# A change to a kernel

A Trainium2 kernel in raw Bass. Each change is traced through the code before it is run; then its result is given, and at the end why.

## The inputs

From the reference program:

~~~python
D_MODEL = 1024
BATCH = 1
SEQ = 512
DEPTH = 2
HEAD_DIM = 64
A_Q_HEADS = 8
A_KV_HEADS = 2
WINDOW = 128
ROPE_DIM = HEAD_DIM // 4
ROPE_THETA = 500000.0
B_HEADS = 4
B_DK = 64
B_DV = 64
C_HEADS = 4
C_DK = 64
C_DV = 64
CONV_WIDTH = 4
CHUNK = 64
D_FF = -(-8 * D_MODEL // (3 * 256)) * 256
D_MIX = A_Q_HEADS * HEAD_DIM + B_HEADS * B_DV + C_HEADS * C_DV
C_CONV_CH = C_HEADS * (2 * C_DK + C_DV)
IN_SIZES = (A_Q_HEADS * HEAD_DIM, A_KV_HEADS * HEAD_DIM, A_KV_HEADS * HEAD_DIM,
            B_HEADS * B_DK, B_HEADS * B_DK, B_HEADS * B_DV, B_HEADS * B_DV,
            C_CONV_CH, C_HEADS * C_DV, C_HEADS, C_HEADS)
D_IN = sum(IN_SIZES)
NORM_EPS = 1e-6
GRID_W = 64
CTX_LEN = 256
A_HEADS = 8
A_HEAD_DIM = 64
ROPE_THETA_2 = 10000.0
Q_BLOCK = 128
B_HEAD_DIM = 128
B_CHUNK = 128
B_CONV = 3
POOL_WINDOWS = (2, 4, 8, 16)
POOL_GROUP = D_MODEL // 4
N_EXPERTS = 16
EC_FACTOR = 2
D_EXPERT = 1024
A_Q = A_HEADS * A_HEAD_DIM
A_KV = A_KV_HEADS * A_HEAD_DIM
def setup_inputs(seed=0):
    out = dict(first_inputs(seed))
    for name, value in second_inputs(seed + 1).items():
        if name != "x":
            out[name + "_2"] = value
    return out
def setup_inputs(seed=0):
    import zlib
    import numpy as np
    out = dict(_drawn_inputs(seed))
    spreads = {}
    factors = {'attn_q_norm': 8.0,
     'attn_k_norm': 8.0,
     'attn_sinks': 8.0,
     'hgrn_out_norm': 5.556,
     'gdn_out_norm': 7.043,
     'ctx_2': 3.091,
     'g_norm1_2': 8.0,
     'g_norm2_2': 6.673,
     'g_qnorm_2': 8.0,
     'g_knorm_2': 8.0,
     'g_hnorm_2': 8.0,
     'g_final_2': 2.965}
    for name, (base, spread) in spreads.items():
        noise = np.random.default_rng([zlib.crc32(name.encode()), seed]).standard_normal(out[name].shape)
        drawn = base * np.exp(spread * noise) if base else spread * noise
        out[name] = __import__('jax').numpy.asarray(drawn.astype(out[name].dtype))
    for name, factor in factors.items():
        out[name] = (out[name] * factor).astype(out[name].dtype)
    return out
~~~

## The kernel

This version passes the check below. Parts that the changes do not touch are left out, as marked.

~~~python
from contextlib import ExitStack
import numpy as np
import concourse.bass as bass
from concourse import mybir
ALU = mybir.AluOpType
ACT = mybir.ActivationFunctionType
F32 = mybir.dt.float32
I32 = mybir.dt.int32
F32R = mybir.dt.float32r
AX = mybir.AxisListType
P = 128
D = 1024
KB = D // P
T = 512
NT = T // P
TC = 256
# ... lines 17 to 19 left out
E = 16
CAP = 2 * T // E
# ... lines 22 to 30 left out
PROJ_PANELS = ((14, 15), (20, 21), (16, 17), (12, 13), (18, 19), (8, 9), (0, 1), (2, 3), (4, 5), (22,), (6, 7), (10, 11))
# ... lines 32 to 43 left out
def constants():
# ... lines 45 to 71 left out
    half = 8
# ... lines 73 to 76 left out
    first = {}
# ... lines 78 to 143 left out
        self.weights, self.layer, self.v, self.cond, self.to = weights, layer, v, cond, to
# ... lines 145 to 161 left out
SIGNALS = {
    "x_in": "DMA: x has landed", "const_in": "DMA: constants, parameters, tables, positions",
    "pos_in": "DMA: the positions again", "stored": "DMA: the output is in DRAM",
    "stage": "an engine is through with a stage",
    "act_step": "ScalarE: its last linked instruction is done", "dve_step": "VectorE: its last linked instruction is done",
    "panel_used": "TensorE: a panel of the ring is free",
    "lb": "VectorE: difference of the bounds' logits", "lb_exp": "ScalarE: its exponential",
    "cond_exp": "ScalarE: exp(-c)", "cond": "VectorE: silu(c), repeated",
    "mod_row": "TensorE: a modulation vector as four rows", "mod_sb": "ScalarE: those rows in SBUF",
    "mod_tr": "TensorE: the rows turned to columns", "mod_ready": "VectorE: a modulation vector as columns",
    "half_used": "TensorE: the upper halves of a panel may be replaced", "hi": "ScalarE: the upper halves of a panel or block", "lo": "VectorE: its lower halves",
    "sq": "ScalarE: squares of a block", "sq_sum": "TensorE: the sums of squares so far",
    "sq_acc": "VectorE: squares of several blocks added up",
    "rstd": "ScalarE: reciprocal root of the mean square", "xn": "VectorE: a normalised block",
    "h": "ScalarE: a block of the modulated norm", "lin": "TensorE: a block of a projection",
    "proj": "ScalarE: that block in SBUF", "y": "TensorE: a block of the mixer's output", "y_used": "VectorE: added to x",
    "gn_sq": "ScalarE: squares", "gn_sum": "TensorE: their sums over a head", "gn_rstd": "ScalarE: reciprocal root",
    "gn": "VectorE: a block normalised by head", "gated": "VectorE: times its gate", "trig": "VectorE: angles", "trig_sb": "ScalarE: their sines",
    "rot": "TensorE: the rotated halves", "roped": "VectorE: a block with rope",
    "krep_pad": "VectorE: zeros before the first key",
    "krep": "TensorE: a k head in both halves", "krep_sb": "ScalarE: in SBUF",
    "vt": "TensorE: v by tokens", "vt_sb": "ScalarE: in SBUF",
    "score": "TensorE: a head's scores", "smax": "VectorE: masked, and their maxima", "pexp": "ScalarE: exponentials",
    "w_mixed": "VectorE: a head's output by tokens, normalised", "probT": "TensorE: turned", "probT_sb": "ScalarE: in SBUF",
    "att": "TensorE: a head's output", "e_att": "TensorE: the output of a pair of heads", "e_out": "VectorE: in SBUF",
    "e_recip": "VectorE: reciprocal sums", "e_rows": "TensorE: two heads' reciprocal sums along the free dimension",
    "b_z": "VectorE: clamped logits", "b_ez": "ScalarE: exp(-z)", "b_f": "VectorE: forget gates", "b_lf": "ScalarE: their logs",
    "b_qk": "VectorE: a level's q and k", "b_score": "TensorE: a head's scores", "b_acc": "VectorE: taken where they hold",
    "b_far": "TensorE: scores between the halves of a chunk", "b_far_sb": "ScalarE: in SBUF",
    "b_spread": "ScalarE: the scores of a chunk's halves, by columns",
    "b_diff": "VectorE: distance to the level's middle", "b_decay": "ScalarE: its decay", "b_qd": "VectorE: distance to the chunk's end",
    "b_v": "TensorE: v by tokens", "b_v_sb": "ScalarE: in SBUF", "b_kd": "VectorE: decayed q and k",
    "b_kdT": "TensorE: k by tokens", "b_kdT_sb": "ScalarE: in SBUF", "b_state": "VectorE: the state before a chunk",
    "b_ds": "TensorE: what a chunk adds", "b_out": "TensorE: the output",
    "conv": "VectorE: a convolved block", "conv_done": "ScalarE: its silu",
    "g_gates": "TensorE: the gates by tokens", "g_gates_sb": "ScalarE: in SBUF, exp(-b), exp(a_log)",
    "g_v": "TensorE: v by tokens", "g_v_raw": "ScalarE: in SBUF", "g_sum": "VectorE: a + dt", "g_ln": "ScalarE: log(1 + exp(-|a|))",
    "g_g": "VectorE: log decays", "g_cum": "TensorE: their sums", "g_cols": "ScalarE: in SBUF",
    "g_rows": "TensorE: a head's sums along the free dimension", "g_eg": "ScalarE: their exponentials",
    "g_diffs": "VectorE: their differences", "g_diff": "VectorE: clamped", "g_decay": "ScalarE: decays",
    "g_kdiff": "VectorE: distance to the chunk's end", "g_kdf": "ScalarE: its decay", "g_brows": "TensorE: a head's beta rows",
    "g_kb": "VectorE: k beta", "g_k": "TensorE: k by tokens", "g_k_sb": "ScalarE: in SBUF",
    "g_score": "TensorE: a head's products", "g_acc": "VectorE: with decay", "g_y": "VectorE: the first level's inverse",
    "g_t": "TensorE: it, turned", "g_t_sb": "ScalarE: in SBUF", "g_al": "VectorE: a level's blocks of two heads",
    "g_x": "TensorE: A T", "g_x_sb": "ScalarE: in SBUF", "g_dy": "TensorE: X^T Y", "g_dt": "TensorE: T X",
    "g_yt": "VectorE: Y of a level", "g_tt": "VectorE: T of a level",
    "g_state": "VectorE: the state before a chunk", "w_att": "TensorE: a head's output by tokens", "g_r": "TensorE: k S", "g_rhs": "VectorE: weighted scores",
    "g_vn": "TensorE: tokens of a pair of experts", "g_ds": "TensorE: a state, or what makes the first ones",
    "g_uw": "TensorE: a chunk's U and W", "g_uw_act": "ScalarE: in SBUF", "g_uw_dve": "VectorE: in SBUF",
    "g_qw": "TensorE: a pair's scores against W", "g_out": "TensorE: a pair's output",
    "gu": "TensorE: a block of gate, then of up", "ff_exp": "ScalarE: silu(gate)", "ff": "VectorE: silu(gate) up",
    "down": "TensorE: a block of the output", "down_x": "VectorE: added to x",
    "ctx_in": "DMA: the context and the layer's tables", "pool_in": "DMA: the pooling tables",
    "lin_c": "TensorE: a block of the context's projection", "proj_c": "ScalarE: in SBUF",
    "m_gates": "TensorE: gates by tokens", "m_raw": "ScalarE: in SBUF", "m_tok": "TensorE: a tile of v or k by tokens",
    "m_tok_sb": "ScalarE: in SBUF", "m_sp": "VectorE: gates with bias", "m_ln": "ScalarE: log(1 + exp(-|f|))",
    "m_lf": "VectorE: log forget gates", "m_b": "TensorE: their sums", "m_b_sb": "ScalarE: in SBUF",
    "m_a": "VectorE: input gates less the sums", "m_turned": "TensorE: log weights by rows, or back",
    "m_cm": "VectorE: running maxima over a tile", "m_prevs": "VectorE: the maximum before each tile", "m_M": "VectorE: a token's maximum, negated",
    "m_rows": "TensorE: a step's masked maxima, on all partitions",
    "m_cols": "VectorE: a step's exponents", "m_ws": "ScalarE: weights of keys and of the state",
    "m_exp": "ScalarE: weights", "m_qk": "TensorE: q k", "m_w": "VectorE: weighted scores",
    "m_wi": "ScalarE: it, weighted", "m_inter": "TensorE: q against the state",
    "m_num": "TensorE: scores against v", "m_kw": "ScalarE: weighted keys", "m_ds": "TensorE: what a step adds",
    "m_state": "VectorE: the state after a step", "m_ss": "VectorE: sums of squares", "m_rs": "ScalarE: reciprocal roots",
    "m_h": "VectorE: normalised output", "m_hT": "TensorE: a head of it by features",
    "r_w": "VectorE: router weights with the norm's scale; its shift's share",
# ... lines 229 to 236 stand in the diff
    "e_act": "VectorE: silu(gate) up", "aT": "TensorE: turned", "aT_sb": "ScalarE: in SBUF",
    "e_down": "TensorE: a pair's output", "y_sb": "ScalarE: gated, upper halves", "y_lo": "VectorE: lower halves", "pooled": "VectorE: a pooled group",
}
TAKES = {
    "b_far": "b_v", "b_far_sb": "b_v_sb", "b_spread": "b_v_sb",
# ... lines 242 to 250 stand in the diff
}
def build(nc, args, out, par):
    a = args
    general, first_t, even_t, pool_t = (packed(t)[1] for t in constants())
    with ExitStack() as ctx:
        sizes = {"ring": RING * PANEL, "consts": general["freq"][1], "stage_tables": pool_t["count16"][1],
                 "params": par["final"][1], "x": KB * T, "h": KB * T, "mix": KB * T, "proj": 23 * T, "work": 15 * T,
# ... lines 258 to 265 left out
        proj_all, work, small = (plain[n] for n in ("proj", "work", "small"))
        proj = proj_all[:, :].rearrange("p (k t) -> p k t", k=23)
        ps = ctx.enter_context(nc.psum_tensor("ps", [P, 8, 512], F32))
# ... lines 269 to 271 left out
        def const(name):
            return consts[:, general[name][0]:general[name][1]]
        def table(where, name):
            return stage_tables[:, where[name][0]:where[name][1]]
        def param(name, k=None):
            lo, hi = par[name]
            return params[:, lo:hi] if k is None else params[:, lo + k:lo + k + 1]
# ... lines 279 to 285 left out
        mod = cut(small, 64, 96, w=2, v=6, k=8)
        coef = cut(small, 160, 32, w=4, k=8)
        stats = small[:, 192:640]
# ... lines 289 to 293 left out
        ones, ident, halves = const("ones"), const("ident"), const("halves")
        def two(buffer, at):
# ... lines 296 to 298 left out
        def m_parts(base, v):
            whole = v.rearrange("p i e -> p (i e)")
            six, two_ = 6 * (P + 1), 8 * (P + 1)
            return ((ps[:, base:base + 2, 0:six // 2], whole[:, 0:six].rearrange("p (b f) -> p b f", b=2)),
                    (ps[:, base + 2, 0:two_ - six], whole[:, six:two_]))
# ... lines 304 to 306 left out
        sq, rstd = two(work, 1024), two(work, 2048)
        sq_mix, sq_proj, sq_work = (cut(v, at, KB * T, k=KB, t=T) for v, at in ((proj_all, 4096), (proj_all, 0), (work, 0)))
        sq_h = h
        cos_t, sin_t = work[:, 0:T], work[:, T:2 * T]
        rope_a, rope_b = two(work, 3072), two(work, 4096)
        gn_sq, gn_rstd = sq, two(work, 6144)
        out_sq, out_rstd = two(work, 4096), two(work, 5120)
        krep = work[:, 5120:5120 + 2 * 640].rearrange("p (g t) -> p g t", g=2)
        prob = hbuf[:, 0:2048].rearrange("p (i n k) -> p i n k", i=2, n=4)
        probT = cut(hbuf, 2048, 1024, j=8, q=P)
        vtok, w_tok = cut(hbuf, 3072, 512, n=4, f=P), cut(work, 0, 2048, n=4, f=T)
        positions = work[:, 7168:7680].bitcast(I32)
        trig_a, trig_k = work[:, 4096:4608], work[:, 4608:5120]
        conv_dst = two(work, 3072)
        in_sq, in_rstd, rope_tmp = two(work, 3072), proj[:, 10:12, :], work[:, 7168:7680]
        log_f = two(work, 4096)
        b_cum, b_e, b_d = (two(hbuf, 1024 * i) for i in range(3))
        b_qk = (two(hbuf, 3072), two(work, 0))
        b_near, b_far = (cut(work, at, 1024, s=2, g=8, t=64) for at in (1024, 2048))
        def uw_of(c):
            return g_uw[:, :, c * 256:c * 256 + 256].rearrange("p u (h e) -> p h u e", h=4)
# ... lines 328 to 330 left out
        b_vt, b_kdt = cut(work, 3072, 1024, c=4, f=256), cut(work, 4096, 1024, c=4, f=256)
        b_s, b_tmp = (cut(work, at, 768, c=3, b=2, e=P) for at in (5120, 5888))
        g_Ac, g_Ar, g_Tc, g_Yc = (cut(work, 1024 * i, 1024, g=16, t=64) for i in range(4))
        g_Xc, g_Y = cut(proj_all, 2048, 1024, g=16, t=64), four(work, 4096)
        g_Yq = g_Y.rearrange("p h (c u t) -> p (h c) u t", u=2, t=64)
        g_vt, g_kdt = cut(proj_all, 4096, 1024, c=4, f=256), cut(proj_all, 5120, 1024, c=4, f=256)
        g_kb = two(proj_all, 9216)
        g_qk, g_L = four(hbuf, 0), four(hbuf, 2048)
        g_al = (cut(proj_all, 3072, 1024, g=16, t=64), cut(hbuf, 2048, 1024, g=16, t=64))
        g_eg = two(proj_all, 1024)
        g_a, g_dg = (cut(work, at, 256, c=2, b=2, e=64) for at in (7168, 7424))
        g_s = cut(work, 6144, 384, c=3, b=2, e=64)
        gate_sq = two(work, 2048)
        apart = proj_all[:, 1536:1536 + 2 * 5120].rearrange("p (u f) -> p u f", u=2)
        g_uw, g_vk = apart[:, :, 1536:2560], apart[:, :, 2560:3584]
# ... lines 346 to 349 left out
        g_g, g_beta, g_gt, g_tot, g_kdf, g_last = (stats[:, 64 + 16 * i:80 + 16 * i] for i in range(6))
        g_sp = stats[:, 160:224]
        x_ctx = cut(proj_all, 0, 2048, k=KB, t=TC)
        hc_lo, hc_hi = cut(work, 0, 2048, k=KB, t=TC), cut(work, 2048, 2048, k=KB, t=TC)
        block_hi = [cut(work, at, 1024, k=KB, n=P) for at in (4096, 5120)]
        e_sq, e_rstd, c_sq = two(proj_all, 14 * T), two(proj_all, 16 * T), cut(proj_all, 10 * T, 2048, k=KB, t=TC)
        c_rstd = cut(proj_all, 18 * T, T, b=2, t=TC)
        e_dst, c_dst = two(proj_all, 16 * T), cut(proj_all, 2 * T, T, b=2, t=TC)
        e_in_sq, e_in_rstd = e_dst, two(proj_all, 14 * T)
        def ctx_proj(i):
            if 2 <= i < 8:
                return work[:, 6144 + (i - 2) * TC:6144 + (i - 1) * TC]
# ... lines 362 to 366 left out
        e_prob, e_probT = cut(work, 0, 3072, i=4, k=768), cut(work, 3072, 1536, i=2, j=6, q=P)
        e_den = stats[:, 64:96]
        m_kt, m_vt = cut(hbuf, 0, 3072, j=6, f=T), cut(work, 0, 6 * 516, j=6, h=4, e=P + 1)
        m_z, m_h = cut(work, 3096, 8 * (P + 1), i=8, e=P + 1), cut(work, 4128, 2048, j=4, f=T)
        m_wT = [cut(proj_all, at, 1024, i=8, t=P) for at in (0, 2048)]
        m_tmp = [cut(buffer, at, 8 * (P + 1), i=8, e=P + 1) for buffer, at in ((proj_all, 7168), (work, 6176))]
        m_kw = [cut(proj_all, at, 1024, i=8, t=P) for at in (1024, 7168)]
        m_max, m_negM = [hbuf[0:64, at:at + 256] for at in (3072, 3328)], hbuf[0:64, 3584:3712]
        m_raw = stats[:, 336:432]
        m_a, m_prev = (cut(stats, at, 64, d=2, n=32) for at in (0, 336))
        m_ig, m_lf, m_b, m_ws, m_tot = (cut(stats, 96 + 48 * i, 48, d=2, n=24) for i in range(5))
# ... lines 378 to 384 stand in the diff
        x_scale, x_shift = (cut(small, at, KB, j=4, kk=2) for at in (0, KB))
        h_tok, sel = cut(mixflat, 0, 4096, n=4, f=D), cut(work, 0, 4096, n=4, c=D)
        x_sel, e_act = cut(work, 4096, 1024, k=KB, c=P), work[:, 5120:6144]
        selT, r_gates = cut(hbuf, 0, 4096, i=8, t=T), stats[:, 428:436]
        y_hi, y_lo = (cut(proj_all, 0, 8192, i=4, u=2, d=D)[:, :, u, :] for u in range(2))
# ... lines 390 to 427 left out
        def expert_panels(l):
            expert_start.append(len(panels))
            for e in range(0, E, 2):
                for w in ("w_exp_gate", "w_exp_up", "w_exp_down"):
                    for j in range(4):
                        for s in range(2):
                            if e == E - 2 and w == "w_exp_down":
# ... lines 435 to 441 left out
        for s, blocks in enumerate(EVEN_PANELS):
# ... lines 443 to 456 left out
        for n in range(len(panels)):
            layers = [l for l in range(2) if 8 <= n - expert_start[l] < 12 * E]
            open_ = list(range(RING))
# ... lines 460 to 471 left out
        def slot(n):
            _, k, width = panels[n]
            if seat[n] >= RING:
                where, start, _ = SPARE[seat[n] - RING]
                if where == "act":
                    whole = proj_all[:, start:start + width]
# ... lines 478 to 508 left out
            def link(ins):
                count[0] += 1
                ins.then_inc(sem[name], 1)
                eng.wait_ge(sem[name], count[0])
# ... lines 513 to 515 left out
        def _(sp):
            for n, (src, k, width) in enumerate(panels):
                if follows[n] is not None:
                    sp.wait_ge(sem["panel_used"], follows[n] + 1)
                elif seat[n] >= RING:
                    l = int(n >= expert_start[1])
                    where = SPARE[seat[n] - RING][0]
                    if where == "gates":
                        sp.wait_ge(sem["r_thr"], l + 1)
                    else:
                        sp.wait_ge(sem["r_logits"], l + 1)
                dst = slot(n).rearrange("p k n -> p (k n)") if n in runs else slot(n)
                sp.dma_start(dst, src).then_inc(slot_in[seat[n]], 16)
# ... lines 529 to 531 left out
        def _(pe):
            due = Due(sem)
            at, free, splits = [0], [0], [0]
            def mm(o, lhsT, rhs, start, stop, signal=None, **kw):
                i = pe.matmul(o, lhsT, rhs, start=start, stop=stop, **kw)
                if signal:
                    i.then_inc(sem[signal], 1)
                elif free[0]:
                    i.then_inc(sem["panel_used"], free[0])
                    free[0] = 0
# ... lines 542 to 545 left out
            def turn(o, i, signal=None, n=P):
                t = pe.transpose(o, i, ident[0:n, 0:n])
                if signal:
                    t.then_inc(sem[signal], 1)
# ... lines 550 to 627 left out
            def project_in():
# ... lines 629 to 637 left out
                for i, b in enumerate(PROJ_ORDER):
                    width = P if b < 22 else 8
                    at_ = next(blocks for blocks in PROJ_PANELS if b in blocks).index(b)
# ... lines 641 to 820 left out
            def delta(l):
# ... lines 822 to 859 left out
                pe.wait_ge(*due("g_k_sb"))
# ... lines 861 to 921 left out
                def of(v, c, b, s):
# ... lines 923 to 930 left out
                for c, signal in ((1, "g_uw_dve"), (2, "g_uw_act")):
                    pe.wait_ge(*due(signal))
# ... lines 933 to 938 left out
                pe.wait_ge(*due("g_uw_dve"))
# ... lines 940 to 993 left out
            def barrier():
                pe.drain().then_inc(sem["stage"], 1)
                pe.wait_ge(*due("stage", 3))
            def project_even():
# ... lines 998 to 1008 left out
                for i, b in enumerate(EVEN_ORDER):
# ... lines 1010 to 1012 left out
                    _, at_, width = even_blocks[i]
# ... lines 1014 to 1113 left out
            def mlstm():
# ... lines 1115 to 1122 left out
                def log_rows(step):
                    tiles = (step, M_BACK[step])
                    for d, mask in enumerate(("mask_b", "mask_f")):
                        mm(ps[:, d, :].rearrange("p (h t) -> p h t", h=4), ident,
                           table(even_t, mask).unsqueeze(1).to_broadcast([P, 4, P]), True, False)
                        for hd in range(4):
                            row = 32 * d + 4 * tiles[d] + hd
                            mm(ps[:, d, hd * P:hd * P + P], ident[0:64, row:row + 1].to_broadcast([64, P]), m_negM,
                               False, hd == 3, "m_rows" if d and hd == 3 else None)
                for what in range(2):
                    for j in range(6):
                        if what or j >= 4:
                            pe.wait_ge(*due("m_tok_sb"))
                        for b in range(4):
# ... lines 1137 to 1139 left out
                            turn(ps[:, j % 4 if what == 0 else (j + 2) % 4, b * P:b * P + P], src, "m_tok" if b == 3 else None)
# ... lines 1141 to 1144 left out
                for d, which in enumerate(("upto", "from")):
                    mm(ps[:, 6, d * 32:d * 32 + 24], const(which), m_lf[:, d, :], True, True)
                    mm(ps[:, 6, 64 + d * 32:64 + d * 32 + 24], ones, m_lf[:, d, :], True, True, "m_b" if d else None)
                vector(1, 5)
                pe.wait_ge(*due("m_a"))
                turn(ps[0:64, 7, 0:P], m_a.rearrange("p d n -> p (d n)"), "m_turned")
# ... lines 1151 to 1153 left out
                mm(ps[:, 7, P:P + 64], m_max_rows.to_broadcast([64, P]), ident[0:64, 0:64], True, True, "m_turned")
                vector(2, 0)
                pe.wait_ge(*due("m_prevs"))
                turn(ps[0:64, 6, 192:192 + P], m_prev.rearrange("p d n -> p (d n)"), "m_turned")
                pe.wait_ge(*due("m_M"))
                turn(ps[:, 7, 320:384], m_negM, "m_turned", 64)
# ... lines 1160 to 1195 left out
                for hd in range(4):
                    for j in range(4):
                        turn(ps[:, 2 + hd, j * P:j * P + P], m_h[:, j, hd * P:hd * P + P], "m_hT" if j == 3 else None)
            def experts(l):
                pe.wait_ge(*due("r_w"))
                for k in range(KB):
                    for n in range(NT):
                        mm(ps[32 * n:32 * n + 32, 2, 0:P], r_w[:, k * E:k * E + 32],
# ... lines 1204 to 1222 stand in the diff
                            pe.wait_ge(*due("r_tok_sb"))
# ... lines 1224 to 1253 stand in the diff
                        w = [panel(), panel()]
                        for kk in range(2):
                            k = 2 * j + kk
                            for half in range(2):
                                for e in range(2):
                                    s = slice(e * 64, e * 64 + 64)
# ... lines 1260 to 1265 stand in the diff
                           "r_slots" if n == NT - 1 else None)
                combined, added, filled = [0], [0], {}
                def claim(bank):
                    if filled.get(bank, -1) >= added[0]:
                        pe.wait_ge(*due("down_x", filled[bank] + 1 - added[0]))
                        added[0] = filled[bank] + 1
                def combine(pairs, m, bank):
                    claim(bank)
                    for p in pairs:
                        s = slice(m * P, m * P + P)
                        mm(ps[:, bank, :], rounded(y_hi[:, p % 4, s]), rounded(selT[:, p, :]), p == pairs[0], False)
                        mm(ps[:, bank, :], rounded(y_lo[:, p % 4, s]), rounded(selT[:, p, :]), False, p == pairs[-1],
                           "down" if p == pairs[-1] else None)
# ... lines 1279 to 1289 stand in the diff
                        turn_selection(gate_tiles[p][0], 6)
                    sources, blocks = combining.get(p, ((), ()))
                    for m in blocks[:2]:
                        combine(sources, m, 6 + m % 2)
                    for bank in (2, 3):
                        claim(bank)
                    if p == 0:
                        pe.wait_ge(*due("r_gates"))
                    pair(2, x_sel, "e_up")
# ... lines 1299 to 1301 left out
                    if p < 7:
                        for bank in (6, 7):
                            claim(bank)
                        gather(p + 1)
# ... lines 1306 to 1308 left out
                    if p < 7:
                        slot_gates(p + 1)
                    for k in range(KB):
                        at_ = k // 2 * 2 * P
                        some = e_act[:, k * P:k * P + P] if p == 7 else e_act[:, at_ + k % 2:at_ + 2 * P:2]
                        turn(ps[:, k // 4, k % 4 * P:k % 4 * P + P], some, "aT" if k % 4 == 3 else None)
# ... lines 1315 to 1320 left out
                    if p < 7:
                        pair(4, e_actT, "e_down", (0, 2), "aT_sb")
# ... lines 1323 to 1403 left out
        def _(act):
# ... lines 1405 to 1410 left out
            def to(signal, ins):
                ins.then_inc(sem[signal], 1)
            def barrier():
                act.drain().then_inc(sem["stage"], 1)
                act.wait_ge(*due("stage", 3))
# ... lines 1416 to 1463 left out
            def squares(of, signal=None, blocks=range(KB)):
                for k in blocks:
                    if signal:
                        act.wait_ge(*due(signal))
# ... lines 1468 to 1592 left out
            def delta(l):
# ... lines 1594 to 1605 left out
                act.wait_ge(*due("g_cum"))
# ... lines 1607 to 1629 left out
                act.wait_ge(*due("g_k"))
# ... lines 1631 to 1636 left out
                def copy_half(signal, v, half, rows=slice(0, P)):
                    act.wait_ge(*due(signal))
# ... lines 1639 to 1650 left out
                for c in (0, 2):
                    act.wait_ge(*due("g_uw", 2 if c else 1))
# ... lines 1653 to 1658 left out
            def swiglu(l):
# ... lines 1660 to 1674 left out
                for n in range(2, down_panels):
                    act.wait_ge(*due("half_used"))
# ... lines 1677 to 1683 left out
                if l == 0:
                    act.wait_ge(*due("half_used"))
# ... lines 1686 to 1775 left out
            def attention():
                for i in range(4):
                    act.wait_ge(*due("krep"))
                    g, c = i // 2, i % 2
                    dst = e_krep[:, g, 0:TC] if c else e_krep[:, g, TC:TC + T]
# ... lines 1781 to 1801 left out
            def mlstm():
# ... lines 1803 to 1851 left out
                to("m_rs", f(stats[:, 16:32], stats[:, 16:32], ACT.Exp, scale=-0.5))
                split_panel()
                split_mix(0, 4)
            def experts(l):
                act.wait_ge(*due("r_logits"))
                to("r_raw_sb", f(r_raw, ps[:, 2, 0:P], ACT.Copy))
                act.wait_ge(*due("r_sub"))
# ... lines 1859 to 1876 stand in the diff
                        for k in range(4 * half, 4 * half + 4):
                            i = f(x_sel[:, k, :], ps[:, 6 + half, k % 4 * P:k % 4 * P + P], ACT.Identity,
                                  scale=x_scale[:, k // 2, k % 2:k % 2 + 1], bias=x_shift[:, k // 2, k % 2:k % 2 + 1])
                        to("x_sel_sb", i)
                selected()
                for p in range(8):
                    act.wait_ge(*due("e_gate"))
                    to("e_exp", f(e_tmp, ps[:, 0:2, :].rearrange("p b f -> p (b f)"), ACT.Silu))
# ... lines 1885 to 1908 left out
            def layer(l):
# ... lines 1910 to 1912 left out
                norm(h, coef[:, 0, :], mod[:, 0, 0, :], mix)
# ... lines 1914 to 1925 left out
                norm(h, coef[:, 1, :], mod[:, 0, 3, :], mix)
# ... lines 1927 to 1929 left out
            act.dma_start(stage_tables[:, 0:first_t["band0"][1]], a["first"]).then_inc(sem["const_in"], 16)
# ... lines 1931 to 1979 left out
        def _(dve):
            due = Due(sem)
            link = make_link(dve, "dve_step")
            tt, ts, stt = dve.tensor_tensor, dve.tensor_scalar, dve.scalar_tensor_tensor
            def to(signal, ins):
                ins.then_inc(sem[signal], 1)
            def barrier():
                dve.drain().then_inc(sem["stage"], 1)
                dve.wait_ge(*due("stage", 3))
# ... lines 1989 to 2004 left out
            def mod_column(plan, n, late=False):
# ... lines 2006 to 2008 left out
                turned = ps[:, at[0], at[1]:at[1] + 256].rearrange("p (j r) -> p j r", j=2)
# ... lines 2010 to 2094 left out
            def columns_out(plan, i, bank):
                vec = plan[i]
                dve.wait_ge(*due("mod_tr"))
                turned = ps[:, bank, 256:512].rearrange("p (j g r) -> p g j r", j=2, g=4)
# ... lines 2099 to 2123 left out
            def hgrn(l):
# ... lines 2125 to 2138 left out
                def gather(n):
                    if n == 1:
                        return
                    dve.wait_ge(*due("b_score"))
                    s = ps[:, n % 2 * 2:n % 2 * 2 + 2, :].rearrange("p s (g t) -> p (s g) t", t=64)
                    o = b_near.rearrange("p s g t -> p (s g) t")
                    if n == 0:
                        to("b_acc", tt(o, s, b_mask[:, 0:1, :].to_broadcast([P, 16, 64]), ALU.mult))
                    else:
                        to("b_acc", dve.copy_predicated(o, b_mask[:, n - 1:n, :].bitcast(I32).to_broadcast([P, 16, 64]), s))
                    dve.wait_ge(*due("b_acc"))
# ... lines 2150 to 2183 left out
            def project_in(l):
                def convolve(b):
                    src, dst = proj[:, 14 + b, :], conv_dst[:, b % 2, :]
# ... lines 2187 to 2240 left out
            def delta(l):
# ... lines 2242 to 2256 left out
                dve.wait_ge(*due("g_ln"))
# ... lines 2258 to 2263 left out
                dve.wait_ge(*due("g_cols"))
# ... lines 2265 to 2299 left out
                dve.wait_ge(*due("g_kdf"))
                link(tt(g_be, g_be, g_beta, ALU.mult))
                dve.wait_ge(*due("g_k_sb"))
# ... lines 2303 to 2345 left out
                for c in (1, 3):
                    dve.wait_ge(*due("g_uw", 2))
                    to("g_uw_dve", dve.tensor_copy(uw_of(c), uw_sums(c)))
# ... lines 2349 to 2407 left out
            def add(gate, m, bank, signal, done):
                dve.wait_ge(*due(signal))
# ... lines 2410 to 2414 left out
            def swiglu(gate, l):
                for jj in range(FB // 2):
# ... lines 2417 to 2419 left out
                    dve.wait_ge(*due("ff_exp", 2))
# ... lines 2421 to 2545 left out
            def mlstm():
# ... lines 2547 to 2574 left out
                src, dst = m_max
                link(dve.tensor_copy(src[:, 64:192], ps[0:64, 7, 0:P]))
                for k in (1, 2, 4, 8, 16, 32, 64):
                    tt(dst[0:32, 64:192], src[0:32, 64:192], src[0:32, 64 - k:192 - k], ALU.max)
                    link(tt(dst[32:64, 64:192], src[32:64, 64:192], src[32:64, 64 + k:192 + k], ALU.max))
                    src, dst = dst, src
# ... lines 2581 to 2630 left out
                for step in range(2, 6):
# ... lines 2632 to 2645 left out
                    link(stt(out=m_u, in0=n, scalar=-1.0, in1=n, op0=ALU.mult, op1=ALU.max))
# ... lines 2647 to 2649 left out
                    if step >= 4:
                        link(tt(tmp[:, :, 0:P], tmp[:, :, 0:P], m_u.unsqueeze(2).to_broadcast([P, 8, P]), ALU.mult))
                    for d in range(2):
# ... lines 2653 to 2656 left out
                        else:
                            i = tt(o, part, m_u[:, 4 * d:4 * d + 4].unsqueeze(2).to_broadcast([P, 4, P]), ALU.mult)
# ... lines 2659 to 2661 left out
                to("m_ss", dve.tensor_reduce(stats[:, 0:16], sqr.rearrange("p j (h e) -> p (j h) e", h=4), AX.X, ALU.add))
                for i in (4, 5):
                    columns_out(plan, i, i - 4)
                dve.wait_ge(*due("m_rs"))
                hs = m_h.rearrange("p j (h e) -> p (j h) e", h=4)
                to("m_h", tt(hs, hs, stats[:, 16:32].unsqueeze(2).to_broadcast([P, 16, P]), ALU.mult))
# ... lines 2668 to 2670 left out
                for hd in range(4):
                    dve.wait_ge(*due("m_hT"))
                    i = stt(out=mix[:, 4 + hd, :], in0=ps[:, 2 + hd, :], scalar=param("hnorm", hd), in1=g[:, hd, :],
                            op0=ALU.mult, op1=ALU.mult)
                link(i)
            def experts(gate, l):
                logits = ps[:, 1, 0:P].rearrange("p (n e) -> p n e", n=4)[:, :, 0:E]
                def rows16(v):
                    return v.unsqueeze(2).to_broadcast([P, 4, E])
                dve.wait_ge(*due("r_turned"))
                link(dve.tensor_copy(r_rstd, ps[:, 5, 0:512:P]))
                link(tt(r_aff, logits, rows16(r_rstd), ALU.mult))
                link(tt(r_aff, r_aff, ps[:, 3, 0:E].unsqueeze(1).to_broadcast([P, 4, E]), ALU.add))
                link(dve.tensor_reduce(r_max, r_aff, AX.X, ALU.max))
                to("r_sub", tt(r_aff, r_aff, rows16(r_max), ALU.subtract))
                dve.wait_ge(*due("r_exp"))
                link(dve.tensor_reduce(r_max, r_aff, AX.X, ALU.add))
                link(dve.reciprocal(r_max, r_max))
                to("r_aff", tt(r_aff, r_aff, rows16(r_max), ALU.mult))
# ... lines 2690 to 2714 stand in the diff
                        s = sel[:, n, lo * CAP:hi * CAP].rearrange("p (e c) -> p e c", e=e)
                        i = tt(s, const("iota").unsqueeze(1).to_broadcast([P, e, CAP]),
                               r_slot[:, n, lo:hi].unsqueeze(2).to_broadcast([P, e, CAP]), ALU.is_equal)
                    to("r_marks", i)
                choose(0, 2)
                choose(2, E)
                dve.wait_ge(*due("r_marks", 2))
                def lower_output(p, banks, s):
                    dve.wait_ge(*due("y_sb"))
                    to("y_lo", stt(out=rounded(y_lo[:, p % 4, s]), in0=ps[:, banks, :].rearrange("p b f -> p (b f)"),
                                   scalar=r_gates[:, p:p + 1], in1=rounded(y_hi[:, p % 4, s]),
                                   op0=ALU.mult, op1=ALU.subtract))
                def slot_gates(p):
                    dve.wait_ge(*due("r_slots"))
                    for r, e in ((slice(0, 64), 2 * p), (slice(64, P), 2 * p + 1)):
                        i = dve.tensor_copy(r_gates[r, p:p + 1], ps[r, 3, e:e + 1])
                    to("r_gates", i)
                slot_gates(0)
                for p in range(8):
# ... lines 2734 to 2739 left out
                    dve.wait_ge(*due("e_exp"))
                    dve.wait_ge(*due("e_up"))
                    to("e_act", tt(e_act, e_tmp, ps[:, 2:4, :].rearrange("p b f -> p (b f)"), ALU.mult))
                    if p < 7:
                        slot_gates(p + 1)
# ... lines 2745 to 2753 left out
            def pooling(gate):
                pad = cut(work, 0, 8 * (T + 2 * PAD), i=8, t=T + 2 * PAD)
                for g, w in enumerate(POOLS):
# ... lines 2757 to 2770 left out
                    c = table(pool_t, f"count{w}").unsqueeze(1).to_broadcast([P, 2, T])
                    m = proj[:, 8 + 2 * g:10 + 2 * g, :]
                    link(stt(out=m, in0=s[:, :, lo:lo + T], scalar=1.0 / w, in1=u, op0=ALU.mult, op1=ALU.subtract))
# ... lines 2774 to 2783 left out
            def layer(l):
# ... lines 2785 to 2794 left out
                project_out(mod[:, 0, 2, :], l)
# ... lines 2796 to 2798 left out
                swiglu(mod[:, 0, 5, :], l)
# ... lines 2800 to 2804 left out
            for n in range(2):
                mod_column(PLANS["start"], n)
            due("sq", KB)
            coefficient(0, param("norm_mix0"), 1)
            lower_panels()
            barrier()
# ... lines 2811 to 2817 stand in the diff
                             coef[:, 1, :].unsqueeze(2).to_broadcast([P, KB, E]), ALU.mult))
# ... lines 2819 to 2824 stand in the diff
            conditions("even")
            due("sq", KB)
            norms_even()
            project_even()
            barrier()
            attention()
# ... lines 2831 to 2833 left out
            project_out(mod[:, 0, 2, :])
# ... lines 2835 to 2837 left out
            link(tt(coef[:, 3, :], mod[:, 1, 2, :], param("s_pool"), ALU.mult))
# ... lines 2839 to 2843 left out
            pooling(coef[:, 3, :])
            moe_layer(1)
            dve.wait_ge(*due("rstd"))
            for k in range(KB):
                to("xn", stt(out=h[:, k, :], in0=x[:, k, :], scalar=param("final", k), in1=rstd[:, 0, :],
                             op0=ALU.mult, op1=ALU.mult))
_INS = ["xT", "positions", "general", "first", "even", "pool", "params", "ada_w", "w_in", "w_out", "w_gate", "w_up",
        "w_down", "ctxT", "w_mod", "w_in_even", "w_out_even", "w_in_odd", "w_pool_grp", "w_exp_gate", "w_exp_up",
        "w_exp_down"]
def arrays(a):
    f = np.ascontiguousarray
    c = dict(zip(("general", "first", "even", "pool"), (packed(t)[0] for t in constants())))
    c["params"] = f(np.concatenate(list(parameters(a).values()), 1))
# ... lines 2857 to 2875 left out
~~~

## The check

Each version is built for the chip and then run in the instruction-level simulator with its race detector on. The run must end, and the outputs must be finite and agree with the reference within bounds. A version can fail by a data race, a semaphore race, a deadlock, NaN or inf, wrong values, a read of memory that it has not written, or a refusal by the build. The simulator fills memory that was never written with NaN and refuses most reads of bytes that still belong to an earlier tile.

## Change 1, to the kernel above

~~~diff
--- before.py
+++ after.py
@@ -229,8 +229,9 @@
     "r_logits": "TensorE: router logits of x by experts", "r_raw_sb": "ScalarE: in SBUF", "r_spread": "TensorE: scale and shift in the order of the gathered features", "r_turned": "TensorE: logits by tokens",
     "r_sub": "VectorE: less their maxima", "r_exp": "ScalarE: exponentials",
     "r_tok": "TensorE: x by tokens, half a tile", "r_tok_sb": "ScalarE: in SBUF", "r_aff": "VectorE: affinities",
-    "r_affT": "TensorE: turned", "r_affT_sb": "ScalarE: in SBUF", "r_thr": "VectorE: each expert's 64th largest",
-    "r_thr_rows": "TensorE: on all partitions", "r_thr_sb": "ScalarE: in SBUF", "r_marks": "VectorE: marks to be counted",
+    "r_affT": "TensorE: turned", "r_affT_sb": "ScalarE: in SBUF", "r_thr": "VectorE: sorted lists of two halves of an expert's tokens, then its 64th largest",
+    "r_fold": "TensorE: the second half's list, reversed, beside the first",
+    "r_thr_rows": "TensorE: on all partitions", "r_marks": "VectorE: marks to be counted",
     "r_count": "TensorE: their running counts", "r_slots": "TensorE: affinities of a slot's token",
     "r_gates": "VectorE: a slot's gate", "selT": "TensorE: a tile's selection, turned", "selT_sb": "ScalarE: in SBUF", "x_sel": "TensorE: a pair's tokens", "x_sel_sb": "ScalarE: in SBUF",
     "e_gate": "TensorE: a pair's gates", "e_up": "TensorE: its ups", "e_exp": "ScalarE: silu(gate)",
@@ -242,9 +243,9 @@
     "gated": "b_z",
     "e_recip": "e_out", "e_att": "g_r", "e_rows": "g_r", "m_sp": "b_z", "m_cols": "b_f", "m_ss": "b_qd", "r_sub": "g_diff",
     "m_raw": "b_ez", "m_ln": "b_lf", "m_b_sb": "g_gates_sb", "m_ws": "b_decay", "hi": "g_decay",
-    "m_rs": "g_kdf", "r_exp": "g_ln", "r_affT_sb": "g_cols", "r_thr_sb": "g_k_sb", "e_exp": "ff_exp",
+    "m_rs": "g_kdf", "r_exp": "g_ln", "r_affT_sb": "g_cols", "e_exp": "ff_exp",
     "m_gates": "g_gates", "m_tok": "b_v", "m_b": "b_kdT", "m_rows": "g_t", "m_inter": "g_t", "m_cm": "m_a", "m_prevs": "m_a", "m_M": "m_a", "m_wi": "m_kw", "m_exp": "m_kw", "r_tok": "g_v",
-    "r_affT": "g_cum", "r_thr_rows": "g_k", "half_used": "g_k", "x_sel": "g_vn", "g_uw": "g_vn", "g_uw_dve": "g_rhs",
+    "r_affT": "g_cum", "r_thr_rows": "r_count", "r_fold": "r_count", "half_used": "g_k", "x_sel": "g_vn", "g_uw": "g_vn", "g_uw_dve": "g_rhs",
     "r_raw_sb": "vt_sb", "r_turned": "b_score", "m_turned": "b_score", "m_ds": "b_ds", "m_qk": "g_r", "w_att": "g_r", "m_num": "g_score",
     "m_w": "g_rhs", "r_w": "r_marks", "m_lf": "g_g", "m_h": "b_kd",
     "m_state": "b_state", "krep_pad": "b_kd", "r_slots": "b_score",
@@ -378,7 +379,9 @@
         m_end, m_dec, m_floor, m_wi = m_ig, m_lf, m_b, cut(stats, 400, 48, d=2, n=24)
         m_u, m_prev_rows, m_max_rows = stats[:, 64:72], stats[0:64, 88:89], stats[0:64, 89:90]
         r_aff, r_gt, r_eq, r_sel, r_slot, r_tmp = (cut(stats, 64 * i, 64, n=4, e=E) for i in range(6))
-        r_top, r_need, r_max, r_thr = stats[:, 384:392], stats[:, 392:408], stats[:, 408:412], stats[:, 412:428]
+        r_marks, r_thr = stats[:, 64:192], stats[:, 384:385]
+        r_need, r_max, r_less = stats[:, 392:408], stats[:, 408:412], stats[:, 412:428]
+        r_top, r_cand = work[:, 7424:7488], work[:, 7488:7552]
         r_affT, r_thr_rows, r_raw = two(work, 6144), work[:, 7168:7296], work[:, 7296:7424]
         r_w, r_shift, r_part = proj_all[:, 11264:11408], cut(proj_all, 11424, 128, k=KB, e=E), proj_all[:, 11408:11424]
         r_rstd = stats[:, 436:440]
@@ -1204,19 +1207,20 @@
                            x[:, k, n * P:n * P + P], k == 0, k == KB - 1, "r_logits" if n == NT - 1 and k == KB - 1 else None)
                 pe.wait_ge(*due("r_w"))
                 mm(ps[:, 3, 0:E], ones, r_part, True, True)
-                for v, of in enumerate((coef[:, 1, :], mod[:, l, 3, :])):
-                    for kk in range(2):
-                        for s in range(2):
-                            at_ = 128 + 8 * v + 4 * kk
-                            mm(ps[64 * s:64 * s + 64, 3, at_:at_ + 4], ident[:, kk:P:2], of[:, s:KB:2], True, True,
-                               "r_spread" if v and kk and s else None)
                 pe.wait_ge(*due("r_raw_sb"))
                 for n in range(NT):
                     turn(ps[:, 5, n * P:n * P + P], rstd[:, 0, n * P:n * P + P])
                 turn(ps[:, 1, 0:P], r_raw, "r_turned")
+                for v, of in enumerate((coef[:, 1, :], mod[:, l, 3, :])):
+                    for kk in range(2):
+                        for s in range(2):
+                            at_ = 8 * v + 4 * kk
+                            mm(ps[64 * s:64 * s + 64, 0, at_:at_ + 4], ident[:, kk:P:2], of[:, s:KB:2], True, True,
+                               "r_spread" if v and kk and s else None)
                 pe.wait_ge(*due("r_aff"))
-                for n in range(NT):
-                    turn(ps[0:E, 1, n * P:n * P + P], r_aff[:, n, :], "r_affT" if n == NT - 1 else None)
+                for n in range(2):
+                    turn(ps[0:2 * E, 1, n * P:n * P + P], r_aff[:, 2 * n:2 * n + 2, :].rearrange("p n e -> p (n e)"),
+                         "r_affT" if n else None)
                 for n in range(NT):
                     for half in range(2):
                         if n:
@@ -1224,30 +1228,31 @@
                         for j in range(4):
                             k = half * 4 + j
                             turn(ps[:, 4 + half, j * P:j * P + P], x[:, k, n * P:n * P + P], "r_tok" if j == 3 else None)
-                due("r_tok_sb", 2)
+                pe.wait_ge(*due("r_thr"))
+                mm(ps[0:E, 2, 0:CAP], ident[0:2 * E, E:2 * E], r_top[0:2 * E, ::-1], True, True, "r_fold")
                 pe.wait_ge(*due("r_thr"))
                 turn(ps[:, 2, 0:E], r_thr_rows[0:E, :], "r_thr_rows", E)
-                for marks in (r_eq, r_sel):
-                    pe.wait_ge(*due("r_marks"))
-                    mm(ps[:, 3, 0:64], const("upto"), marks.rearrange("p n e -> p (n e)"), True, False)
-                    for n in range(1, NT):
-                        mm(ps[:, 3, n * E:64], ones, marks.rearrange("p n e -> p (n e)")[:, 0:64 - n * E], False,
-                           marks is r_sel and n == NT - 1, "r_count" if marks is r_sel and n == NT - 1 else None)
-                    if marks is r_eq:
-                        mm(ps[:, 3, 0:64].rearrange("p (n e) -> p n e", n=4), ones,
-                           r_need.unsqueeze(1).to_broadcast([P, 4, E]), False, True, "r_count")
+                pe.wait_ge(*due("r_marks"))
+                counts = ps[:, 3, 0:2 * 64].rearrange("p (v f) -> p v f", v=2)
+                marks = r_marks.rearrange("p (v f) -> p v f", v=2)
+                mm(ps[:, 3, 0:2 * 64], const("upto"), r_marks, True, False)
+                for n in range(1, NT):
+                    mm(counts[:, :, n * E:64], ones, marks[:, :, 0:64 - n * E], False, False)
+                for v, whole in enumerate((r_less, r_need)):
+                    mm(counts[:, v, :].rearrange("p (n e) -> p n e", n=4), ones,
+                       whole.unsqueeze(1).to_broadcast([P, 4, E]), False, v == 1, "r_count" if v else None)
                 def turn_selection(n, bank):
                     for p in range(8):
                         turn(ps[:, bank + p // 4, p % 4 * P:p % 4 * P + P], sel[:, n, p * P:p * P + P],
                              "selT" if p == 7 else None)
-                def gather(p):
-                    for m in range(KB):
+                def gather(p, blocks=range(KB)):
+                    for m in blocks:
                         for n in range(NT):
                             at_ = m // 2 * 2 * P
                             mm(ps[:, 6 + m // 4, m % 4 * P:m % 4 * P + P], h_tok[:, n, at_ + m % 2:at_ + 2 * P:2],
                                sel[:, n, p * P:p * P + P], n == 0, n == NT - 1,
                                "x_sel" if m % 4 == 3 and n == NT - 1 else None)
-                def pair(banks, lhs, signal, arriving=(), source=None):
+                def pair(banks, lhs, signal, arriving=(), source=None, late=()):
                     for j in range(4):
                         if j in arriving:
                             pe.wait_ge(*due(source))
@@ -1260,6 +1265,8 @@
                                     mm(ps[s, banks + half, :], lhs[:, k, s], w[e][:, kk, half * 512:half * 512 + 512],
                                        k == 0, k == KB - 1, signal if k == KB - 1 and half and e else None)
                         free[0] += 2
+                        if j == 0 and late:
+                            gather(0, late)
                 def slot_gates(p):
                     for n in range(NT):
                         mm(ps[:, 3, 0:E], sel[:, n, p * P:p * P + P], r_aff[:, n, :], n == 0, n == NT - 1,
@@ -1279,11 +1286,13 @@
                     filled[bank] = combined[0]
                     combined[0] += 1
                 pe.wait_ge(*due("r_marks"))
-                gather(0)
-                pe.wait_ge(*due("r_marks"))
-                slot_gates(0)
+                pe.wait_ge(*due("r_tok_sb", 2))
+                gather(0, range(0, 6))
                 for p in range(8):
-                    pair(0, x_sel, "e_gate", (0, 2), "x_sel_sb")
+                    pair(0, x_sel, "e_gate", (0, 2), "x_sel_sb", () if p else range(6, KB))
+                    if p == 0:
+                        pe.wait_ge(*due("r_marks"))
+                        slot_gates(0)
                     if p:
                         pe.wait_ge(*due("y_lo"))
                     if p in gate_tiles:
@@ -1859,18 +1868,16 @@
                 to("r_exp", f(r_aff, r_aff, ACT.Exp))
                 act.preload_act_table_set("silu_and_others")
                 act.wait_ge(*due("r_affT"))
-                to("r_affT_sb", f(r_affT[0:E, 0, :], ps[0:E, 1, :], ACT.Copy))
+                to("r_affT_sb", f(r_affT[0:2 * E, 0, 0:256], ps[0:2 * E, 1, 0:256], ACT.Copy))
                 for i in range(8):
                     n, half = i // 2, i % 2
                     act.wait_ge(*due("r_tok"))
                     to("r_tok_sb", f(h_tok[:, n, half * 512:half * 512 + 512], ps[:, 4 + half, :], ACT.Copy,
                                      scale=r_rstd[:, n:n + 1]))
                 act.wait_ge(*due("r_spread"))
-                spread = ps[:, 3, 128:144].rearrange("p (v kk j) -> p v j kk", v=2, kk=2)
+                spread = ps[:, 0, 0:16].rearrange("p (v kk j) -> p v j kk", v=2, kk=2)
                 f(x_scale, spread[:, 0, :, :], ACT.Copy)
                 link(f(x_shift, spread[:, 1, :, :], ACT.Copy))
-                act.wait_ge(*due("r_thr_rows"))
-                to("r_thr_sb", f(r_thr, ps[:, 2, 0:E], ACT.Copy))
                 def selected():
                     for half in range(2):
                         act.wait_ge(*due("x_sel"))
@@ -2690,25 +2697,31 @@
                 dve.wait_ge(*due("r_aff"))
                 dve.wait_ge(*due("r_affT_sb"))
                 for i in range(CAP // 8):
-                    src, dst = r_affT[0:E, i % 2, :], r_affT[0:E, (i + 1) % 2, :]
-                    link(dve.max(r_top[0:E, :], src))
+                    src, dst = (r_affT[0:2 * E, (i + v) % 2, 0:256] for v in range(2))
+                    best = r_top[0:2 * E, 8 * i:8 * i + 8]
+                    link(dve.max(best, src))
                     if i < CAP // 8 - 1:
-                        link(dve.match_replace(dst, r_top[0:E, :], src, -1.0))
-                to("r_thr", dve.tensor_copy(r_thr_rows[0:E, :], r_top[0:E, 7:8].to_broadcast([E, P])))
-                dve.wait_ge(*due("r_thr_sb"))
-                def each(v):
-                    return v.unsqueeze(1).to_broadcast([P, 4, E])
-                link(tt(r_gt, r_aff, each(r_thr), ALU.is_gt))
-                link(tt(r_eq, r_aff, each(r_thr), ALU.is_equal))
-                to("r_marks", dve.tensor_reduce(r_need, r_gt.rearrange("p n e -> p e n"), AX.X, ALU.add))
+                        link(dve.match_replace(dst, best, src, -1.0))
+                to("r_thr", dve.memset(stats[:, 385:386], 0.0))
+                dve.wait_ge(*due("r_fold"))
+                link(tt(r_cand[0:E, :], r_top[0:E, :], ps[0:E, 2, 0:CAP], ALU.max))
+                link(dve.tensor_reduce(r_thr[0:E, :], r_cand[0:E, :], AX.X, ALU.min))
+                to("r_thr", dve.tensor_copy(r_thr_rows[0:E, :], r_thr[0:E, :].to_broadcast([E, P])))
+                due("r_thr", 2)
+                dve.wait_ge(*due("r_thr_rows"))
+                least = ps[:, 2, 0:E].unsqueeze(1).to_broadcast([P, 4, E])
+                link(tt(r_gt, r_aff, least, ALU.is_gt))
+                link(dve.tensor_reduce(r_need, r_gt.rearrange("p n e -> p e n"), AX.X, ALU.add))
+                ts(r_less, r_need, -1.0, None, ALU.mult)
+                to("r_marks", tt(r_eq, r_aff, least, ALU.is_equal))
                 dve.wait_ge(*due("r_marks"))
                 dve.wait_ge(*due("r_count"))
-                counts = ps[:, 3, 0:64].rearrange("p (n e) -> p n e", n=4)
-                link(stt(out=r_tmp, in0=counts, scalar=float(CAP), in1=r_eq, op0=ALU.is_le, op1=ALU.mult))
-                to("r_marks", tt(r_sel, r_tmp, r_gt, ALU.add))
-                dve.wait_ge(*due("r_marks"))
-                dve.wait_ge(*due("r_count"))
-                link(tt(r_slot, counts, r_sel, ALU.mult))
+                above, equal = (ps[:, 3, 64 * v:64 * v + 64].rearrange("p (n e) -> p n e", n=4) for v in range(2))
+                link(stt(out=r_tmp, in0=equal, scalar=float(CAP), in1=r_eq, op0=ALU.is_le, op1=ALU.mult))
+                link(tt(r_sel, r_tmp, r_gt, ALU.add))
+                link(ts(r_slot, equal, float(CAP), None, ALU.min))
+                link(tt(r_slot, r_slot, above, ALU.add))
+                link(tt(r_slot, r_slot, r_sel, ALU.mult))
                 def choose(lo, hi):
                     e = hi - lo
                     for n in range(NT):
@@ -2811,7 +2824,6 @@
             for l in range(2):
                 layer(l)
             def moe_layer(w):
-                barrier()
                 router = param(f"router{w}")[:, 0:KB * E].rearrange("p (k e) -> p k e", k=KB)
                 dve.memset(r_w[:, KB * E:], 0.0)
                 to("r_w", tt(r_w[:, 0:KB * E].rearrange("p (k e) -> p k e", k=KB), router,
@@ -2819,6 +2831,7 @@
                 link(tt(r_shift, router, mod[:, w, 3, :].unsqueeze(2).to_broadcast([P, KB, E]), ALU.mult))
                 to("r_w", dve.tensor_reduce(r_part, r_shift.rearrange("p k e -> p e k"), AX.X, ALU.add))
                 due("r_w", 2)
+                barrier()
                 due("rstd")
                 experts(mod[:, w, 5, :], w)
                 barrier()
~~~

### Trace

1. The diff, hunk by hunk.
 - SIGNALS: `r_thr` gets two meanings, `r_fold` is new, `r_thr_sb` goes.
 - TAKES: `r_thr_rows` and `r_fold` now ride on `r_count`.
 - Views: `r_marks` = stats 64:192, `r_thr` = stats 384, `r_less` = 412:428, `r_top` and `r_cand` = work 7424:7552.
 - TensorE: `r_spread` moves from bank 3 to bank 0; two 32-row turns replace four 16-row ones; the fold goes to bank 2; counts use bank 3, columns 0:128; the first gather is split 6 + 2.
 - ScalarE: copies 32 rows of 256; the threshold copy goes.
 - VectorE: sort over 32 rows, fold, thresholds from PSUM, one counting round.
 - `moe_layer`: the barrier moves after the `r_w` writes.

2. Sort. `turn(ps[0:2 * E, 1, n * P:n * P + P], r_aff[:, 2 * n:2 * n + 2, :]...)` puts tiles 0 and 2 on rows 0..15, and tiles 1 and 3 on rows 16..31. Eight trips of `dve.max` fill `r_top` columns 0:8, 8:16, ..., 56:64 with buffers alternating 0, 1, 0...; the last trip omits the replace. `ident[0:2 * E, E:2 * E]` selects row 16+e, reversed. max(a[i], b[63-i]) is the set of the 64 largest of the union, and its minimum is the 64th largest. The algebra holds. The reversed slice is an operand with step -1 along the free dimension; whether the builder's slicing takes it is not shown, so some build risk remains.

3. Counting. `r_marks` covers `r_gt` (64:128) and `r_eq` (128:192). With G tokens above the threshold, `above` = cumGT - G and `equal` = cumEQ + G. An equal token is kept while cumEQ + G <= 64. Slot = min(cumEQ + G, 64) + cumGT - G = cumGT + min(cumEQ, 64 - G), which is 1..64 in order for selected tokens. `r_less` is written unlinked just before the marking `r_eq` instruction on the same engine; the PSUM page calls VectorE's queue strict FIFO, and PE's wait follows the later instruction's increment. That reasoning is adequate but not a stated completion rule. The opening start=True matmul covers all 128 columns, so bank 3 is cleared once.

4. Shared `r_count` per layer: PE adds 1 for fold, 1 for `r_thr_rows`, 1 for the count; VectorE waits for them in that order. PE's second `r_thr` wait holds until VectorE has read the fold, so bank 2 is not rewritten early. The removed `r_thr_sb` had one producer and one waiter, both removed.

5. Gather split. `r_marks` gives 1 for `r_eq`, 2 for the choices. PE waits for the first, then `choose(0, 2)`, which fills the columns that p = 0 needs. Blocks 0..5 signal `x_sel` at m = 3; `pair` at j = 0 waits for the first `x_sel_sb`, then issues blocks 6 and 7, signalling at m = 7; j = 2 waits for the second. No cycle. The bank 0 spread is read on ScalarE before the `x_sel_sb` increments that admit `pair(0, ...)`, and the link waits for the second copy.

6. Who else waits on `r_thr`? Increments per expert layer are now two: `to("r_thr", dve.memset(stats[:, 385:386], 0.0))` and `to("r_thr", dve.tensor_copy(r_thr_rows...` . VectorE and PE each advance by two. SP, however, is untouched: `sp.wait_ge(sem["r_thr"], l + 1)` for a spare seat whose `where == "gates"`.
 - l = 0: waits for 1, now met by the memset after the sort, before the threshold copy.
 - l = 1: waits for 2, which layer 0's second increment already meets. Before the change, value 2 was reached only at layer 1's threshold.

7. Does another line hold SP back in layer 1? The branch is taken only when `follows[n]` is None, so no `panel_used` wait applies to that panel. SP's earlier panels may wait on the ring, and an "act" seat may wait for `r_logits` >= 2; even that comes before layer 1's affinities are turned, sorted and thresholded. Nothing printed orders this DMA after layer 1's sort. The `moe_layer` barrier joins three engines (`due("stage", 3)`), not SP.

8. What would the early DMA hit? Any "gates" address would stand in omitted lines. The old wait protects something in use until layer 1's threshold and free afterwards. `r_affT` (work 6144:7168) has just that lifetime: ScalarE writes it after `r_affT`, VectorE reads and rewrites it until the memset. If the seat lies there, or in anything that layer 1 uses before its sort ends, `sp.dma_start(dst, src)` writes those bytes with no order against those accesses. In layer 0 the first increment follows the linked last `dve.max`, so `r_affT` itself is finished there.

9. The moved barrier: VectorE now writes `r_w` (proj_all 11264:11424) while PE or ScalarE may still finish the preceding stage. Pooling names blocks 8..15 of `proj`, below 11264. The even layer's use of block 22 is left out, so this stays open. PE waits for `r_w`, so its reads are ordered.

10. Ranking. The arithmetic, the PSUM banks and the engine-to-engine counts close. The certain disagreement is SP's unchanged count: in layer 1 its guard passes one layer early, leaving a panel DMA unordered against work on the guarded region. Its seat is unseen, but the guard's purpose gives a race as the likely first report; step 9 and the reversed slice are lesser risks. The forecast is a data race.

Verdict before the run: it fails with a data race (chance of passing: 14 in 100).

### Result

The version passed the check. It also gave the right result on a Trainium2 chip.

## Why change 1 passed

A near version failed with a data race:

~~~text
PsumBankConflict: PSUM bank conflict (core 0): PE WRITE(ps) and the earlier Activation READ(ps) both use PSUM bank 6, partitions 0-31, and nothing orders them: the earlier instruction is Activation instruction #1119 and engine PE is only synchronized with Activation instructions through #1115.
Prior Instruction I-17665 : ACT Activation out=[dt.float32@small_set+8:[[640, 128], [1, 8]]] in=[dt.float32@ps_set+3080:[[4096, 128], [1, 4], [4, 2]], 0, 1, 0] func=ActivationFunctionType.Copy  update:S[act_step]++1
[cut]
~~~

From that version to this one:

~~~diff
--- before.py
+++ after.py
@@ -1216,5 +1216,5 @@
                         for s in range(2):
                             at_ = 8 * v + 4 * kk
-                            mm(ps[64 * s:64 * s + 64, 6, at_:at_ + 4], ident[:, kk:P:2], of[:, s:KB:2], True, True,
+                            mm(ps[64 * s:64 * s + 64, 0, at_:at_ + 4], ident[:, kk:P:2], of[:, s:KB:2], True, True,
                                "r_spread" if v and kk and s else None)
                 pe.wait_ge(*due("r_aff"))
@@ -1229,5 +1229,4 @@
                             k = half * 4 + j
                             turn(ps[:, 4 + half, j * P:j * P + P], x[:, k, n * P:n * P + P], "r_tok" if j == 3 else None)
-                due("r_tok_sb", 2)
                 pe.wait_ge(*due("r_thr"))
                 mm(ps[0:E, 2, 0:CAP], ident[0:2 * E, E:2 * E], r_top[0:2 * E, ::-1], True, True, "r_fold")
@@ -1288,4 +1287,5 @@
                     combined[0] += 1
                 pe.wait_ge(*due("r_marks"))
+                pe.wait_ge(*due("r_tok_sb", 2))
                 gather(0, range(0, 6))
                 for p in range(8):
@@ -1876,5 +1876,5 @@
                                      scale=r_rstd[:, n:n + 1]))
                 act.wait_ge(*due("r_spread"))
-                spread = ps[:, 6, 0:16].rearrange("p (v kk j) -> p v j kk", v=2, kk=2)
+                spread = ps[:, 0, 0:16].rearrange("p (v kk j) -> p v j kk", v=2, kk=2)
                 f(x_scale, spread[:, 0, :, :], ACT.Copy)
                 link(f(x_shift, spread[:, 1, :, :], ACT.Copy))
~~~

The delicate place is the removal of ScalarE's `r_thr_sb` copy. Queued after the `r_tok_sb` copies and `x_shift`, it had, through VectorE's `r_marks`, held PE's gather behind all of them. Two replacements keep the order.

First, `spread` lies in bank 0. The next printed writer of bank 0, `pair(0, x_sel, "e_gate", (0, 2), "x_sel_sb", ...)`, waits for `x_sel_sb`. ScalarE increments that only after `link(f(x_shift, ...))` has completed. In the near version `spread` lay in bank 6, which `gather` writes. The message's read at `ps_set+3080` is bank 6 (6 × 512 = 3072) plus 8: the `x_shift` copy, #1119. The PE instruction is not named; it is likely a gather matmul.

Second, `pe.wait_ge(*due("r_tok_sb", 2))` now waits. The loop takes six of eight increments and the near version merely counted the last two. #1115 is likely copy i = 5, which makes #1119 fit two more `r_tok_sb` copies, `x_scale`, then `x_shift`. Gather's reads of `h_tok` tile 3 were therefore unordered too; the message stops before that. This wait alone would reach only i = 7 and would not cover `spread` in bank 6 (not run).

The rule is the message's; the PSUM page agrees: different engines need ordering per bank and quadrant.

The trace in hindsight. Steps 8 and 10 went wrong. Steps 6 and 7 stand on the printed lines: if a seat is a "gates" one, `sp.wait_ge(sem["r_thr"], l + 1)` can be met in layer 1 by layer 0's second increment. Step 8 then took as given that the old wait protects bytes in use until layer 1's threshold, and step 10 made that supposed purpose the ground for forecasting a race. No printed line gives that address, and here an early wait would be a race only if the DMA met an overlapping, unordered access. The passing version has the same line, and the detector reported no race; whether any seat is a "gates" one is not shown. Step 9's range is also off: `r_w` is 11264:11408, and with `r_part` and `r_shift` the early writes reach 11552, still inside block 22.

Step 5 closed bank 0 correctly. No step visited the change from `due("r_tok_sb", 2)` to `pe.wait_ge(*due("r_tok_sb", 2))`, although `r_thr_sb` was removed; step 4 checked only its producer and waiter, not the order it carried. Counting eight increments against six loop waits shows that the new wait is needed, and that it closes the `h_tok` reads.

To carry over. When a change removes a cross-engine handoff, list every earlier instruction whose order it carried, and find the wait (new or already there), drain or barrier that now orders each before the next access that conflicts with it, if need be after a move to a different PSUM bank.
